# A change to a kernel

A Trainium2 kernel in raw Bass. Each change is traced through the code before it is run; then its result is given, and at the end why.

## The inputs

From the reference program:

~~~python
D_MODEL = 1024
BATCH = 1
SEQ = 512
DEPTH = 1
MEM_LEN = 256
HG_HEADS = 4
HG_DK = 128
HG_DV = 128
HG_WIDTH = HG_HEADS * HG_DV
HG_CHUNK = 64
SG_GROUPS = 4
SG_DIM = 128
SG_WIDTH = SG_GROUPS * SG_DIM
SG_CHUNK = 128
MIX_WIDTH = HG_WIDTH + SG_WIDTH
IN_WIDTH = 4 * HG_WIDTH + 2 * SG_WIDTH
X_HEADS = 4
X_HEAD_DIM = D_MODEL // X_HEADS
D_FF = 2816
ALPHA = (2.0 * DEPTH) ** 0.25
BETA = (8.0 * DEPTH) ** -0.25
LN_EPS = 1e-5
HEAD_DIM = 64
N_Q_HEADS = 8
N_KV_HEADS = 2
Q_PER_KV = N_Q_HEADS // N_KV_HEADS
ATTN_WIDTH = N_Q_HEADS * HEAD_DIM
KV_WIDTH = N_KV_HEADS * HEAD_DIM
ROPE_PAIRS = HEAD_DIM // 4
ROPE_THETA = 10000.0
Q_BLOCK = 128
POOL_WINDOWS = (2, 4, 8, 16)
N_POOL_GROUPS = len(POOL_WINDOWS)
POOL_WIDTH = D_MODEL - ATTN_WIDTH
POOL_GROUP_DIM = POOL_WIDTH // N_POOL_GROUPS
MIX_WIDTH_2 = ATTN_WIDTH + POOL_WIDTH
IN_WIDTH_2 = ATTN_WIDTH + 2 * KV_WIDTH + POOL_WIDTH
D_FF_2 = ((8 * D_MODEL // 3 + 255) // 256) * 256
GRID_W = 64
EPS = 1e-6
def setup_inputs(seed=0):
    out = dict(first_inputs(seed))
    for name, value in second_inputs(seed + 1).items():
        if name != "x":
            out[name + "_2"] = value
    return out
def setup_inputs(seed=0):
    import zlib
    import numpy as np
    out = dict(_drawn_inputs(seed))
    spreads = {}
    factors = {'ln1_b': 4.378,
     'hg_norm_g': 4.742,
     'sg_ln_g': 6.535,
     'sg_ln_b': 8.0,
     'sg_b_s': 4.916,
     'ln2_b': 5.184,
     'mem_ln_g': 8.0,
     'mem_ln_b': 8.0,
     'ln3_b': 5.337,
     'ln4_b': 5.355,
     'q_norm_g_2': 8.0,
     'k_norm_g_2': 8.0,
     'pool_b_2': 5.959,
     'pool_scale_2': 2.829,
     'norm2_g_2': 3.077}
    for name, (base, spread) in spreads.items():
        noise = np.random.default_rng([zlib.crc32(name.encode()), seed]).standard_normal(out[name].shape)
        drawn = base * np.exp(spread * noise) if base else spread * noise
        out[name] = __import__('jax').numpy.asarray(drawn.astype(out[name].dtype))
    for name, factor in factors.items():
        out[name] = (out[name] * factor).astype(out[name].dtype)
    return out
~~~

## The kernel

This version passes the check below. Parts that the changes do not touch are left out, as marked.

~~~python
from contextlib import ExitStack
import numpy as np
import concourse.bass as bass
from concourse import mybir
F32 = mybir.dt.float32
F32R = mybir.dt.float32r
I32 = mybir.dt.int32
ACT = mybir.ActivationFunctionType
ALU = mybir.AluOpType
AX = mybir.AxisListType
P = 128
T = 512
# ... lines 13 to 19 left out
SG = 4
# ... lines 21 to 30 left out
BANKS = 4
# ... lines 32 to 76 left out
def build(nc, A, out):
    ctx = ExitStack()
    with ctx:
# ... lines 80 to 89 left out
        bank = [ctx.enter_context(nc.psum_tensor(f"bank{i}", [P, T], F32)) for i in range(8)]
# ... lines 91 to 140 left out
        mv = take("mv", [P, SG, T])
# ... lines 142 to 212 left out
        class Phase:
            def __init__(self, name, kind, base, K, n, src, width):
                self.name, self.kind, self.base, self.K, self.n, self.src, self.width = name, kind, base, K, n, src, width
        phases, blocks = {}, []
        def add(name, kind, K, n, src, width=P):
            ph = Phase(name, kind, len(blocks), K, n, src, width)
            phases[name] = ph
            blocks.extend((ph, j) for j in range(n))
# ... lines 221 to 235 left out
        add("mk", "lin", KD, KD, lambda j: cols(A["xa_w_k"][0], 0, KD, j))
        add("mv", "lin", KD, KD, lambda j: A["xa_w_v"][0].rearrange("(k p) f -> p k f", p=P)[
            :, 2 * (j % 4):2 * (j % 4) + 2, j // 4 * T:(j // 4 + 1) * T], T)
        add("xq", "lin", KD, KD, lambda j: cols(A["xa_w_q"][0], 0, KD, j))
        add("xo", "lin", KD, KD, lambda j: cols(A["xa_w_o"][0], 0, KD, j))
        add_ffn("f2", A["ffn2_w_gate"][0], A["ffn2_w_up"][0], A["ffn2_w_down"][0])
        add("in2", "lin", KD, 10, lambda j: cols(A["w_in_2"][0], 0, KD, IN2_ORDER[j]))
        add("out2", "lin", KD, KD, lambda j: cols(A["w_out_2"][0], 0, KD, j))
        add_ffn("f3", A["w_gate_2"][0], A["w_up_2"][0], A["w_down_2"][0])
        TILE0 = {"f1": 0, "f2": F // P, "f3": 2 * (F // P)}
        def part_tile0(name):
            return TILE0[name[:2]] + sum(PARTS[:int(name[-1])])
        raw_ready = [sem(f"raw_ready{i}") for i in range(RAW)]
        hi_ready = sem("hi_ready")
        raw_quarter = [sem(f"raw_quarter{i}") for i in range(3)]
        hi_quarter = sem("hi_quarter")
        lo_quarter = sem("lo_quarter_by_pool"), sem("lo_quarter_by_dve")
        lo_pool = sem("lo_by_pool")
        lo_dve = sem("lo_by_dve")
        block_done = sem("block_done")
        hidden_hi = sem("hidden_hi")
        bank_free = sem("bank_free")
        gate_done = sem("gate_done")
        value_done = sem("value_done")
        hidden_ready = sem("hidden_ready")
        act_dve = sem("operand_tile_by_dve")
        act_pool = sem("operand_tile_by_pool")
        square_done = sem("square_done")
        sums_done = sem("sums_done")
        stat_mean = sem("stat_mean")
        stat_sq = sem("stat_sq")
        class Signal:
            def __init__(self, s, base):
                self.sem, self.base = s, base
            def at(self, n):
                return self.sem, self.base + n
        class NormSignals:
            def __init__(self, s, norms=0, operands=0):
                self.first = Signal(s["first_half_product"], 4 * norms)
                self.added = Signal(s["first_half_added"], 4 * norms)
                self.squares = Signal(s["squares"], 12 * norms)
                self.sums = Signal(s["sums"], 10 * norms)
                self.mean = Signal(s["mean"], 2 * norms)
                self.sq = Signal(s["mean_of_squares"], 2 * norms)
                self.mean_sq = Signal(s["mean_squared"], 2 * norms)
                self.var = Signal(s["variance"], 2 * norms)
                self.rstd = Signal(s["rstd"], 2 * norms)
                self.normed = Signal(s["normed"], 16 * norms)
                self.scaled = Signal(s["scaled"], 16 * norms)
                self.hi = Signal(s["operand_hi"], 16 * operands)
                self.lo_pool = Signal(s["operand_lo_by_pool"], 8 * operands)
                self.lo_dve = Signal(s["operand_lo_by_dve"], 8 * operands)
        half_sems = {n: sem(f"half_{n}") for n in (
            "first_half_product", "first_half_added", "squares", "sums", "mean", "mean_of_squares", "mean_squared", "variance",
            "rstd", "normed", "scaled", "operand_hi", "operand_lo_by_pool", "operand_lo_by_dve")}
        rms1_sems = dict(half_sems)
        for n in ("squares", "mean_of_squares", "rstd", "scaled"):
            rms1_sems[n] = sem(f"rms1_{n}")
        HALVED = {"ln1": NormSignals(half_sems), "ln3": NormSignals(half_sems, 1, 1), "ln4": NormSignals(half_sems, 2),
                  "rms1": NormSignals(rms1_sems, 0, 2), "rms2": NormSignals(half_sems, 3, 3)}
        mean_sq = sem("mean_squared")
        var_ready = sem("var_ready")
        rstd_ready = sem("rstd_ready")
        scaled = sem("scaled")
        normed = sem("normed")
        hi_act = sem("hi_act")
        dve_chain = sem("dve_chain")
        act_chain = sem("act_chain")
        pool_chain = sem("pool_chain")
        def linker(eng, s):
            n = [0]
            def link(ins):
                n[0] += 1
                ins.then_inc(s, 1)
                eng.wait_ge(s, n[0])
            return link
        POOL, DVE = 0, 1
        DVE_SPLITS = ("out", "mk", "mv", "xq", "xo", "in2", "out2")
        def lo_owner(b):
            if 0 <= b - phases["in2"].base < 4:
                return POOL
            return DVE if b == 1 or 0 <= b - phases["f3_up0"].base < 2 or b - phases["in"].base in (4, 5, 6) or (b % 2 and blocks[b][0].name in DVE_SPLITS) else POOL
        LO = {}
        for b in range(len(blocks)):
            own = (lo_pool, lo_dve)[lo_owner(b)]
            LO[b] = own, 1 + sum(x[0] is own for x in LO.values())
        def plain(ph, j):
            return ph.base + j
        def freed(ph, j):
            return plain(ph, j) + 1
        def load_block(eng, ph, j):
            b = ph.base + j
            if b >= RAW:
                eng.wait_ge(block_done, b - RAW + 1)
            src = ph.src(j // 2, j % 2) if ph.kind == "up" else ph.src(j)
            dst = wraw[:, b % RAW, 0:ph.K * P].rearrange("p (k f) -> p k f", f=ph.width)
            eng.dma_start(dst, src).then_inc(raw_ready[b % RAW], 16)
        def wait_raw(eng, b):
            eng.wait_ge(raw_ready[b % RAW], 16 * (b // RAW + 1))
        def wait_hi_slot(eng, b):
            if b >= 4:
                eng.wait_ge(block_done, b - 4 + 1)
        def split_hi(eng, b):
            n = blocks[b][0].K * P
            wait_raw(eng, b)
            wait_hi_slot(eng, b)
            eng.copy(whi[:, b % 4, 0:n], wraw[:, b % RAW, 0:n]).then_inc(hi_ready, 1)
        def split_lo(eng, b):
            n = blocks[b][0].K * P
            eng.wait_ge(hi_ready, b + 1)
            eng.tensor_tensor(wlo[:, b % RAW, 0:n], wraw[:, b % RAW, 0:n], whi[:, b % 4, 0:n],
                              ALU.subtract).then_inc(LO[b][0], 1)
        def quarter(p):
            return slice(p * D // 4, (p + 1) * D // 4)
        def load_quarter(eng, ph, b, p):
            dst = wraw[:, b, quarter(p)].rearrange("p (k f) -> p k f", f=ph.width)
            eng.dma_start(dst, ph.src(0, b)[:, 2 * p:2 * p + 2, :]).then_inc(raw_quarter[p] if p < 3 else raw_ready[b], 16)
        def split_quarter_hi(eng, b, p):
            if p < 3:
                eng.wait_ge(raw_quarter[p], 32)
            else:
                eng.wait_ge(raw_ready[b], 16)
            eng.copy(whi[:, b, quarter(p)], wraw[:, b, quarter(p)]).then_inc(hi_quarter if p < 3 else hi_ready, 1)
        def wait_quarter_hi(eng, b, p):
            if p < 3:
                eng.wait_ge(hi_quarter, 2 * p + b + 1)
            else:
                eng.wait_ge(hi_ready, b + 1)
        def split_quarter_lo(eng, b, p):
            wait_quarter_hi(eng, b, p)
            eng.tensor_tensor(wlo[:, b, quarter(p)], wraw[:, b, quarter(p)], whi[:, b, quarter(p)],
                              ALU.subtract).then_inc(lo_quarter[b] if p < 3 else LO[b][0], 1)
        def wait_quarter_lo(eng, b, p):
            if p < 3:
                eng.wait_ge(lo_quarter[b], p + 1)
            else:
                eng.wait_ge(*LO[b])
        def act_weights(eng, b):
            if b >= len(blocks):
                return
            split_hi(eng, b)
        def pool_weights(eng, b):
            if b >= len(blocks):
                return
            if lo_owner(b) == POOL:
                split_lo(eng, b)
        def dve_weights(eng, b):
            if b >= len(blocks):
                return
# ... lines 385 to 394 stand in the diff
        def multiply(eng, ph, j, xhi, xlo, width=T):
            b = ph.base + j
            o = bank_of(ph, j)[:, 0:width]
            eng.wait_ge(hi_ready, b + 1)
            wait_bank(eng, ph, j)
            for k in range(ph.K):
                w = whi[:, b % 4, k * P:(k + 1) * P]
                eng.matmul(o, w, xhi[:, k, :], start=(k == 0), stop=False)
                eng.matmul(o, w, xlo[:, k, :], start=False, stop=False)
            eng.wait_ge(*LO[b])
            for k in range(ph.K):
                mm = eng.matmul(o, wlo[:, b % RAW, k * P:(k + 1) * P], xhi[:, k, :],
                                start=False, stop=(k == ph.K - 1))
            mm.then_inc(block_done, 1)
        def multiply_two(eng, ph, xhi, xlo, width, ready, order=None):
            eng.wait_ge(hi_ready, ph.base + 2)
            for j in range(2):
                wait_bank(eng, ph, j)
                eng.wait_ge(*LO[ph.base + j])
            for n, k in enumerate(order or range(ph.K)):
                hi = HI_OF.get(ph.name.split("_")[0])
                if hi is None:
                    eng.wait_ge(*ready(n))
                else:
                    eng.wait_ge(hi_act, hi + n + 1)
                for j in range(2):
                    b = ph.base + j
                    o = bank_of(ph, j)[:, 0:width]
                    eng.matmul(o, whi[:, b % 4, k * P:(k + 1) * P], xhi[:, k, :], start=(n == 0), stop=False)
                    eng.matmul(o, wlo[:, b % RAW, k * P:(k + 1) * P], xhi[:, k, :], start=False, stop=False)
                eng.wait_ge(*ready(n))
                for j in range(2):
                    b = ph.base + j
                    o = bank_of(ph, j)[:, 0:width]
                    mm = eng.matmul(o, whi[:, b % 4, k * P:(k + 1) * P], xlo[:, k, :], start=False, stop=(n == ph.K - 1))
                    if n == ph.K - 1:
                        mm.then_inc(block_done, 1)
        def multiply_hidden(eng, ph, t0):
            eng.wait_ge(hi_ready, ph.base + 2)
            for j in range(2):
                wait_bank(eng, ph, j)
                eng.wait_ge(*LO[ph.base + j])
            for k in range(ph.K):
                eng.wait_ge(hidden_hi, t0 + k + 1)
                for j in range(2):
                    b, o = ph.base + j, bank_of(ph, j)[:, :]
                    eng.matmul(o, whi[:, b % 4, k * P:(k + 1) * P], hhi[:, k, :], start=(k == 0), stop=False)
                    eng.matmul(o, wlo[:, b % RAW, k * P:(k + 1) * P], hhi[:, k, :], start=False, stop=False)
                eng.wait_ge(hidden_ready, t0 + k + 1)
                for j in range(2):
                    b, o = ph.base + j, bank_of(ph, j)[:, :]
                    mm = eng.matmul(o, whi[:, b % 4, k * P:(k + 1) * P], hlo[:, k, :], start=False, stop=(k == ph.K - 1))
                    if k == ph.K - 1:
                        mm.then_inc(block_done, 1)
        def bank_of(ph, j):
            return bank[bank_number(ph, j)]
        def wait_block(eng, ph, j):
            eng.wait_ge(block_done, plain(ph, j) + 1)
        NORMS = {"ln1": (True, V_LN1G, V_LN1B), "ln2": (True, V_LN2G, V_LN2B),
                 "ln3": (True, V_LN3G, V_LN3B), "ln4": (True, V_LN4G, V_LN4B),
                 "rms1": (False, V_N1, None), "rms2": (False, V_N2, None)}
        MAKERS = {"f1": [DVE] * KD, "out": [POOL, DVE, POOL, DVE, POOL, DVE, DVE, POOL], "xq": [DVE] * KD, "xo": [DVE] * KD, "out2": [DVE] * KD}
        MEAN_BANK = {"ln2": 6}
        SQ_BANK = {"ln2": 7}
        HALF_MEAN = {norm: (4, 6) for norm in ("ln1", "ln3", "ln4")}
        HALF_SQ = {"ln1": (5, 7), "ln3": (5, 7), "ln4": (5, 7), "rms1": (bank_number(phases["in2"], 2), 4), "rms2": (5, 7)}
        HALF_MAKERS = [DVE, POOL] * (KD // 2)
        def mean_half(norm, h):
            return bank[HALF_MEAN[norm][h]][:, COLS[h]]
        def square_half_mean(norm, h):
            return bank[HALF_SQ[norm][h]][:, COLS[h]]
        def square_number(j, h):
            return j + 1 if j < 4 else 4 + 4 * h + j - 3
        def sum_number(j, h):
            return max(j, 1) if j < 4 else 3 + 4 * h + j - 3
        def low_half(norm, h, k):
            own = HALF_MAKERS[k]
            return (HALVED[norm].lo_pool, HALVED[norm].lo_dve)[own].at(
                h * HALF_MAKERS.count(own) + HALF_MAKERS[:k + 1].count(own))
        def mean_of(norm):
            return bank[MEAN_BANK[norm]][:, :]
        def square_mean_of(norm):
            return bank[SQ_BANK[norm]][:, :]
        def scaled_tile(k):
            return scaled_ring[:, k % 4, :]
# ... lines 480 to 563 left out
        s_kxh = sem("memory_keys_hi")
# ... lines 565 to 644 left out
        def in_dst(c):
# ... lines 646 to 648 left out
            return split({IV0: ivt[:, n % 2, :], G0: mg[:, n, :], U0: mu[:, n % SG, :], V0: mv[:, n % SG, :]}[group])
# ... lines 650 to 699 left out
        def _(sp):
# ... lines 701 to 727 left out
            def stream(name):
                ph = phases[name]
                for j in range(4 if ph.base == 0 else 0, ph.n):
# ... lines 731 to 751 left out
            for name in ("mk", "mv", "xq", "xo"):
# ... lines 753 to 780 left out
        def _(act):
            link = linker(act, act_chain)
            def hi_stream(ph, j):
                act_weights(act, ph.base + j + AHEAD)
# ... lines 785 to 929 left out
            def ffn(name, last, once=None):
                for part in range(len(PARTS)):
                    ph = phases[f"{name}_up{part}"]
                    t0 = part_tile0(ph.name)
                    for j in range(ph.n):
                        if j % 2 == 0:
                            silu_gate(ph, j, t0)
                        if j or ph.base == 0 or part:
# ... lines 938 to 961 left out
            def mixer(kind, n):
# ... lines 963 to 993 left out
                elif kind == "gelu":
                    wait_in(act, V0 + n if n < SG else U0 + n - SG)
                    x = mv[:, n, :] if n < SG else mu[:, n - SG, :]
# ... lines 997 to 1052 left out
            def key_hi(j):
                wait_block(act, phases["mk"], j)
                act.activation(kxhi[:, j, :], bank_of(phases["mk"], j)[:, 0:MEM], ACT.Identity, scale=(D // XH) ** -0.5).then_inc(s_kxh, 1)
# ... lines 1056 to 1058 left out
            def value_hi(half):
                wait_block(act, phases["mv"], 4 * half + 3)
                for m in range(MT):
                    act.copy(vxhi[:, m, half * T:(half + 1) * T], bank[2 * half + m][:, :]).then_inc(s_vxh, 1)
            for m in range(2 * KD):
                if 1 <= m <= KD:
                    key_hi(m - 1)
                hi_stream(phases["mk"], m)
# ... lines 1067 to 1108 left out
            layer_norm_halves(phases["xo"], phases["f2_up0"], "ln3")
# ... lines 1110 to 1179 left out
            scale_norm_halves(phases["out2"], phases["f3_up0"], "rms2")
            ffn("f3", None)
        @block.gpsimd
        def _(pool):
            link = linker(pool, pool_chain)
            def lo_stream(ph, j):
                pool_weights(pool, ph.base + j + AHEAD)
            def low(norm, h, k):
                s, at = HALVED[norm], COLS[h]
                if HALF_MAKERS[k] == POOL:
# ... lines 1190 to 1192 left out
            def tail(ph, nx, norm):
                for j in range(6):
                    lo_stream(ph, j)
                if norm == "rms1":
                    lo_stream(ph, 6)
                low(norm, 0, 1)
                if norm != "rms1":
                    lo_stream(ph, 6)
                for k in range(2, KD):
                    low(norm, 0, k)
                lo_stream(ph, 7)
                lo_stream(nx, 0)
                for k in range(KD):
                    low(norm, 1, k)
            def ffn(name, last):
                for part in range(len(PARTS)):
                    ph = phases[f"{name}_up{part}"]
                    for j in range(ph.n):
                        if j or ph.base == 0 or part:
                            lo_stream(ph, j)
# ... lines 1213 to 1216 left out
                    for j in range(KD):
                        lo_stream(ph, j)
# ... lines 1219 to 1237 left out
            for n, tasks in enumerate(plan):
# ... lines 1239 to 1248 left out
                if 0 < n < 23:
                    lo_stream(phases["in"], n)
            for n, k in enumerate(OUT_TILES):
                if by("out", n) == POOL:
                    pool.wait_ge(hi_act, n + 1)
                    pool.tensor_tensor(split(out_lo(k)), mixed(k), split(out_hi(k)), ALU.subtract).then_inc(act_pool, 1)
                if n == 4:
                    lo_stream(phases["in"], 23)
            for j in range(KD):
                lo_stream(phases["out"], j)
# ... lines 1259 to 1262 left out
            for name in ("mk", "mv", "xq"):
                for j in range(KD):
                    lo_stream(phases[name], j)
            tail(phases["xo"], phases["f2_up0"], "ln3")
            ffn("f2", lambda ph: tail(ph, phases["in2"], "rms1"))
            for j in range(1, 10):
                lo_stream(phases["in2"], j)
# ... lines 1270 to 1286 left out
            tail(phases["out2"], phases["f3_up0"], "rms2")
            ffn("f3", None)
        @block.vector
        def _(dve):
            link = linker(dve, dve_chain)
            def lo_stream(ph, j):
                dve_weights(dve, ph.base + j + AHEAD)
# ... lines 1294 to 1341 left out
                s, at = HALVED[norm], COLS[h]
                if h == 0:
                    dve.wait_ge(*s.first.at(j - 3))
                else:
                    wait_block(dve, ph, j)
                i = dve.scalar_tensor_tensor(out=res[:, j, at], in0=res[:, j, at], scalar=scale,
                                             in1=bank_of(ph, j)[:, at], op0=ALU.mult, op1=ALU.add)
                if h == 0:
                    i.then_inc(s.added.sem, 1)
                else:
                    i.then_inc(bank_free, 1)
            def sum_tile(norm, j, h=None):
                s, at = HALVED[norm], slice(0, T) if h is None else COLS[h]
                dve.wait_ge(*s.squares.at(square_number(j, h or 0)))
                if j > 1:
                    dve.wait_ge(*s.sums.at(sum_number(j, h or 0) - 1))
                last = (res[:, 0, at], square[:, 0, at]) if j == 1 else (sum1[:, at], sum2[:, at])
                if NORMS[norm][0]:
                    dve.tensor_tensor(sum1[:, at], last[0], res[:, j, at], ALU.add)
                dve.tensor_tensor(sum2[:, at], last[1], square[:, j % 2, at], ALU.add).then_inc(s.sums.sem, 1)
            def variance(norm, h):
                s, at = HALVED[norm], COLS[h]
                dve.wait_ge(*s.sq.at(h + 1))
                dve.wait_ge(*s.mean_sq.at(h + 1))
                both = square_half_mean(norm, h)
                link(dve.tensor_tensor(both, both, var[:, 0, at], ALU.subtract))
                dve.tensor_scalar(var[:, 1, at], both, 0.0, None, ALU.max).then_inc(s.var.sem, 1)
            def centre(norm, h, k):
                at = COLS[h]
                link(dve.tensor_tensor(res[:, k, at], res[:, k, at], mean_half(norm, h), ALU.subtract))
            def scale_tile(norm, h, k):
                s, at = HALVED[norm], COLS[h]
                dve.wait_ge(*s.rstd.at(h + 1))
                dve.tensor_tensor(res[:, k, at], res[:, k, at], square_half_mean(norm, h), ALU.mult).then_inc(s.scaled.sem, 1)
            def standardise(norm, h, k):
                centre(norm, h, k)
                scale_tile(norm, h, k)
            def rescale(norm, h, k):
                s, at = HALVED[norm], COLS[h]
                dve.wait_ge(*s.rstd.at(h + 1))
                if norm == "rms1":
                    dve.wait_ge(*HALVED["ln4"].normed.at(8 * h + k + 1))
                if k >= 4:
                    dve.wait_ge(*low_half(norm, h, k - 4))
                dve.scalar_tensor_tensor(out=scaled_tile(k)[:, at], in0=res[:, k, at], scalar=vcol(NORMS[norm][1] + k),
                                         in1=square_half_mean(norm, h), op0=ALU.mult, op1=ALU.mult).then_inc(s.scaled.sem, 1)
            def low(norm, h, k):
                s, at = HALVED[norm], COLS[h]
                if HALF_MAKERS[k] == DVE:
                    dve.wait_ge(*(s.normed if norm in ("ln1", "ln3") else s.hi).at(8 * h + k + 1))
                    src = res[:, k, at] if norm in ("ln1", "ln3") else scaled_tile(k)[:, at]
                    dve.tensor_tensor(alo[:, k, at], src, ahi[:, k, at], ALU.subtract).then_inc(s.lo_dve.sem, 1)
            def tail(ph, norm, alpha):
                for j in range(4):
                    if j >= 2:
                        sum_tile(norm, j - 1)
                    add_res(ph, j, alpha)
                    lo_stream(ph, j)
                sum_tile(norm, 3)
                add_half(ph, norm, 4, 0, alpha)
                lo_stream(ph, 4)
                for j in range(5, KD):
                    sum_tile(norm, j - 1, 0) if j > 4 else None
                    add_half(ph, norm, j, 0, alpha)
                sum_tile(norm, KD - 1, 0)
                add_half(ph, norm, 4, 1, alpha)
                sum_tile(norm, 4, 1)
                if norm != "rms2":
                    lo_stream(ph, 5)
            def layer_norm_halves(ph, nx, norm, alpha):
                tail(ph, norm, alpha)
                variance(norm, 0)
                centre(norm, 0, 0)
                centre(norm, 0, 1)
                scale_tile(norm, 0, 0)
                scale_tile(norm, 0, 1)
                add_half(ph, norm, 5, 1, alpha)
                lo_stream(ph, 6)
                standardise(norm, 0, 2)
                low(norm, 0, 0)
                sum_tile(norm, 5, 1)
                standardise(norm, 0, 3)
                standardise(norm, 0, 4)
                add_half(ph, norm, 6, 1, alpha)
                lo_stream(ph, 7)
                low(norm, 0, 2)
                standardise(norm, 0, 5)
                sum_tile(norm, 6, 1)
                standardise(norm, 0, 6)
                add_half(ph, norm, 7, 1, alpha)
                standardise(norm, 0, 7)
                low(norm, 0, 4)
                low(norm, 0, 6)
                lo_stream(nx, 0)
                variance(norm, 1)
                centre(norm, 1, 0)
                centre(norm, 1, 1)
                scale_tile(norm, 1, 0)
                scale_tile(norm, 1, 1)
                for k in range(2, KD):
                    standardise(norm, 1, k)
                    low(norm, 1, k - 2)
                low(norm, 1, 6)
            def scale_norm_halves(ph, nx, norm, alpha):
                tail(ph, norm, alpha)
                rescale(norm, 0, 0)
                rescale(norm, 0, 1)
                low(norm, 0, 0)
                lo_stream(ph, 5)
                add_half(ph, norm, 5, 1, alpha)
                rescale(norm, 0, 2)
                sum_tile(norm, 5, 1)
                rescale(norm, 0, 3)
                lo_stream(ph, 6)
                low(norm, 0, 2)
                add_half(ph, norm, 6, 1, alpha)
                lo_stream(ph, 7)
                rescale(norm, 0, 4)
                sum_tile(norm, 6, 1)
                rescale(norm, 0, 5)
                low(norm, 0, 4)
                add_half(ph, norm, 7, 1, alpha)
                rescale(norm, 0, 6)
                rescale(norm, 0, 7)
                low(norm, 0, 6)
                lo_stream(nx, 0)
                for k in range(KD):
                    rescale(norm, 1, k)
                    if k:
                        low(norm, 1, k - 1)
                low(norm, 1, KD - 1)
            def two_norms_halves(ph, nx, alpha):
                tail(ph, "ln4", alpha)
                variance("ln4", 0)
                centre("ln4", 0, 0)
                centre("ln4", 0, 1)
                scale_tile("ln4", 0, 0)
                scale_tile("ln4", 0, 1)
                add_half(ph, "ln4", 5, 1, alpha)
                standardise("ln4", 0, 2)
                sum_tile("ln4", 5, 1)
                standardise("ln4", 0, 3)
                standardise("ln4", 0, 4)
                add_half(ph, "ln4", 6, 1, alpha)
                standardise("ln4", 0, 5)
                sum_tile("ln4", 6, 1)
                standardise("ln4", 0, 6)
                add_half(ph, "ln4", 7, 1, alpha)
                standardise("ln4", 0, 7)
                variance("ln4", 1)
                centre("ln4", 1, 0)
                centre("ln4", 1, 1)
                scale_tile("ln4", 1, 0)
                scale_tile("ln4", 1, 1)
                for k in range(KD):
                    rescale("rms1", 0, k)
                    if k >= 1:
                        low("rms1", 0, k - 1)
                for k in range(2, KD):
# ... lines 1501 to 1505 left out
            def ffn(name, alpha, scale, last, once=None):
                for part in range(len(PARTS)):
                    ph = phases[f"{name}_up{part}"]
                    t0 = part_tile0(ph.name)
                    for j in range(ph.n):
                        if j % 2:
                            hidden(ph, j, t0, scale)
                        if j or ph.base == 0 or part:
                            lo_stream(ph, j)
# ... lines 1515 to 1520 left out
                    for j in range(KD):
                        add_res(ph, j, alpha if part == 0 else 1.0)
                        lo_stream(ph, j)
# ... lines 1524 to 1588 left out
            def mixer(kind, n):
# ... lines 1590 to 1659 left out
                elif kind == "bias":
                    dve.wait_ge(s_sm, n + 1)
                    dve.scalar_tensor_tensor(out=mv[:, n, :].rearrange("p (n f) -> p n f", f=P),
# ... lines 1663 to 1670 left out
                elif kind == "spatial":
                    dve.wait_ge(s_gv, 4 + n + 1)
                    dve.wait_ge(s_so, n + 1)
                    dve.tensor_tensor(mu[:, n, :], mu[:, n, :], mv[:, n, :], ALU.mult).then_inc(s_mul, 1)
# ... lines 1675 to 1679 left out
            for n, tasks in enumerate(plan):
# ... lines 1681 to 1684 left out
                if n == 23:
                    lo_stream(phases["in"], 22)
# ... lines 1687 to 1692 left out
                if 0 < n < 22:
                    lo_stream(phases["in"], n)
# ... lines 1695 to 1700 left out
            lo_stream(phases["in"], 23)
            for j in range(KD):
                add_sums(j - 1)
                add_res(phases["out"], j, ALPHA)
                lo_stream(phases["out"], j)
# ... lines 1706 to 1726 left out
            for j in range(KD):
                dve.wait_ge(s_kxh, j + 1)
                dve.scalar_tensor_tensor(out=kxlo[:, j, :], in0=bank_of(phases["mk"], j)[:, 0:MEM], scalar=(D // XH) ** -0.5,
                                         in1=kxhi[:, j, :], op0=ALU.mult, op1=ALU.subtract).then_inc(bank_free, 1)
                lo_stream(phases["mk"], j)
# ... lines 1732 to 1738 left out
            for j in range(KD):
                lo_stream(phases["mv"], j)
# ... lines 1741 to 1768 left out
            for j in range(KD):
                dve.wait_ge(s_qxh, j + 1)
                dve.tensor_tensor(qxlo[:, j, :], bank_of(phases["xq"], j)[:, :], qxhi[:, j, :], ALU.subtract).then_inc(bank_free, 1)
                lo_stream(phases["xq"], j)
# ... lines 1773 to 1790 left out
            layer_norm_halves(phases["xo"], phases["f2_up0"], "ln3", ALPHA)
# ... lines 1792 to 1810 left out
                    dve.wait_ge(s_rope, 32)
                    dve.wait_ge(s_hrot, j + 1)
                    if j:
                        dve.wait_ge(s_hr, j)
                    link(dve.tensor_tensor(r3[:, :], bank[6 + j % 2][:, :], rope[:, 1, :], ALU.mult))
                    link(dve.tensor_tensor(x, x, rope[:, 0, :], ALU.mult))
                    dve.tensor_tensor(x, x, r3[:, :], ALU.add).then_inc(s_hr, 1)
                elif kind == "take_v":
                    dve.wait_ge(s_svT, 1)
                    dve.tensor_copy(sv[:, :, 1:5:2, :], bank[7][:, :].rearrange("p (n g f) -> p n g f", g=2, f=HD)).then_inc(s_dupc, 1)
                elif kind == "take_k":
                    for g in range(2):
                        dve.wait_ge(s_kh, g + 1)
                        dve.tensor_tensor(klo[:, g, :], bank[DUP_BANK[g]][:, :], khi[:, g, :], ALU.subtract).then_inc(s_dupc, 1)
                elif kind == "stack":
                    for n in range(2):
                        own, other = slice(HD * n, HD * n + HD), slice(HD * (1 - n), HD * (1 - n) + HD)
                        dve.wait_ge(s_sth, 2 * (j - 1) + n + 1)
                        dve.tensor_tensor(sst[other, 2 * (j - 1) + n, :], x[own, :], sst[own, 2 * (j - 1) + n, :],
                                          ALU.subtract).then_inc(s_stl, 1)
            for j, tasks in enumerate(plan2):
                for task in tasks:
                    prepare(*task)
                wait_block(dve, phases["in2"], j)
                if j == 6:
                    link(dve.memset(sv[:, :, 0:5:2, :], 1.0))
                    link(dve.memset(su[:, :, 0:8], 0.0))
                    link(dve.memset(su[:, :, 8 + T:16 + T], 0.0))
                dve.tensor_copy(in2_dst(j), bank_of(phases["in2"], j)[:, :]).then_inc(bank_free, 1)
                if j:
                    lo_stream(phases["in2"], j)
            def take_transposed(h, st):
                dve.wait_ge(s_pT, 2 * XH + TT * h + st + 1)
                if h >= 2:
                    dve.wait_ge(s_pv, 2 * XH + h - 1)
                dve.tensor_copy(psT[:, h % 2, st, :], bank[3][:, :]).then_inc(s_pcd, 1)
            def divide(h):
                own, other = rows_of(h)
                dve.wait_ge(s_si, h + 1)
                dve.tensor_tensor(ao[own, (h // 2) % 2, :], bank[6 + h % 2][own, :], rinv[own, h % 2, :], ALU.mult).then_inc(s_pn, 1)
            def attended_lo(h):
                if h % 2:
                    dve.wait_ge(s_ah, 2 * XH + h // 2 + 1)
                    dve.tensor_tensor(alo[:, h // 2, :], ao[:, (h // 2) % 2, :], ahi[:, h // 2, :],
                                      ALU.subtract).then_inc(act_dve, 1)
            for h in range(QH):
                self_max(h + 1, 0)
                self_max(h + 1, 1)
                take_transposed(h, 0)
                if h >= 2:
                    divide(h - 2)
                self_max(h + 1, 2)
                self_max(h + 1, 3)
                if 0 <= h - POOL_AT - 1 < 4:
                    n = h - POOL_AT - 1
                    g = POOL_ORDER[n]
                    dve.wait_ge(s_pmm, n + 1)
                    if n >= 2:
                        dve.wait_ge(*operand("out2", OUT2_TILES.index(4 + POOL_ORDER[n - 2])))
                    dve.tensor_scalar(po[:, n % 2, :], bank[5][:, :], vcol(V_POOLB + g), vcol(V_POOLS + g),
                                      ALU.add, ALU.mult).then_inc(s_py, 1)
                if 0 <= h - POOL_AT - 2 < 4:
                    n = h - POOL_AT - 2
                    dve.wait_ge(s_pyh, n + 1)
                    g = POOL_ORDER[n]
                    dve.tensor_tensor(alo[:, 4 + g, :], po[:, n % 2, :], ahi[:, 4 + g, :], ALU.subtract).then_inc(act_dve, 1)
                if h >= 2:
                    attended_lo(h - 2)
            divide(QH - 2)
            divide(QH - 1)
            attended_lo(QH - 1)
            scale_norm_halves(phases["out2"], phases["f3_up0"], "rms2", 1.0)
            ffn("f3", 1.0, 1.0, None)
        @block.tensor
        def _(pe):
            def linear(name, ready=None, xhi=ahi, xlo=alo, width=T, after=None, order=None, n=KD):
                ph = phases[name]
                multiply_two(pe, ph, xhi, xlo, width, ready or made(name), order=order)
                for j in range(n):
                    if j >= 2:
                        multiply(pe, ph, j, xhi, xlo, width)
                    if j >= 1 and after:
                        after(j)
            def made(layer):
                return lambda k: operand(layer, k)
            def stats(norm):
                pe.wait_ge(sums_done, SUM_STEPS)
                pe.matmul(mean_of(norm), mats[:, C_MEAN, :], sum1[:, :], start=True, stop=True).then_inc(stat_mean, 1)
                pe.matmul(square_mean_of(norm), mats[:, C_MEAN, :], sum2[:, :], start=True, stop=True).then_inc(stat_sq, 1)
            def half_stats(ph, norm, h):
                s, at, last = HALVED[norm], COLS[h], KD - 1
                pe.wait_ge(*s.sums.at(sum_number(last - h, h)))
                if NORMS[norm][0]:
                    i = pe.matmul(mean_half(norm, h), mats[:, C_MEAN, :], sum1[:, at], start=True, stop=(h == 0))
                    if h:
                        pe.wait_ge(bank_free, freed(ph, last))
                        i = pe.matmul(mean_half(norm, h), mats[:, C_MEAN, :], res[:, last, at], start=False, stop=True)
                    i.then_inc(s.mean.sem, 1)
                i = pe.matmul(square_half_mean(norm, h), mats[:, C_MEAN, :], sum2[:, at], start=True, stop=(h == 0))
                if h:
                    pe.wait_ge(*s.squares.at(square_number(last, h)))
                    i = pe.matmul(square_half_mean(norm, h), mats[:, C_MEAN, :], square[:, last % 2, at], start=False, stop=True)
                i.then_inc(s.sq.sem, 1)
            def multiply_half(ph, j, h, xhi, xlo):
                b, at = ph.base + j, COLS[h]
                o = bank_of(ph, j)[:, at]
                pe.wait_ge(hi_ready, b + 1)
                for k in range(ph.K):
                    w = whi[:, b % 4, k * P:(k + 1) * P]
                    pe.matmul(o, w, xhi[:, k, at], start=(k == 0), stop=False)
                    pe.matmul(o, w, xlo[:, k, at], start=False, stop=False)
                pe.wait_ge(*LO[b])
                for k in range(ph.K):
                    mm = pe.matmul(o, wlo[:, b % RAW, k * P:(k + 1) * P], xhi[:, k, at],
                                   start=False, stop=(k == ph.K - 1))
                return mm
            def tail(ph, norm, xhi, xlo):
                s = HALVED[norm]
                for j in range(4, KD):
                    wait_bank(pe, ph, j)
                    multiply_half(ph, j, 0, xhi, xlo).then_inc(s.first.sem, 1)
                for j in range(4, KD):
                    pe.wait_ge(*s.added.at(j - 3))
                    multiply_half(ph, j, 1, xhi, xlo).then_inc(block_done, 1)
                    if j == 4:
                        half_stats(ph, norm, 0)
            def pair_half(nx, norm, h, between=None):
                s, at = HALVED[norm], COLS[h]
                pe.wait_ge(hi_ready, nx.base + 2)
                for j in range(2):
                    if h == 0:
                        wait_bank(pe, nx, j)
                    pe.wait_ge(*LO[nx.base + j])
                for k in range(KD):
                    if between:
                        between(k)
                    pe.wait_ge(*s.hi.at(8 * h + k + 1))
                    for j in range(2):
                        b, o = nx.base + j, bank_of(nx, j)[:, at]
                        pe.matmul(o, whi[:, b % 4, k * P:(k + 1) * P], ahi[:, k, at], start=(k == 0), stop=False)
                        pe.matmul(o, wlo[:, b % RAW, k * P:(k + 1) * P], ahi[:, k, at], start=False, stop=False)
                    pe.wait_ge(*low_half(norm, h, k))
                    for j in range(2):
                        b, o = nx.base + j, bank_of(nx, j)[:, at]
                        mm = pe.matmul(o, whi[:, b % 4, k * P:(k + 1) * P], alo[:, k, at], start=False, stop=(k == KD - 1))
                        if h and k == KD - 1:
                            mm.then_inc(block_done, 1)
            STATS_AT = 3
            def head(nx, norm, between, middle=None):
                pair_half(nx, norm, 0, between)
                wait_bank(pe, nx, 2)
                multiply_half(nx, 2, 0, ahi, alo)
                if middle:
                    middle()
                wait_bank(pe, nx, 3)
# ... lines 1966 to 1969 left out
            def one_norm(ph, nx, norm, xhi, xlo):
                tail(ph, norm, xhi, xlo)
# ... lines 1972 to 1990 left out
            def ffn(name, last, once=None):
                for part in range(len(PARTS)):
                    ph = phases[f"{name}_up{part}"]
                    if ph.base == 0:
                        first_blocks(ph)
                    for j in range(0 if part else 2 if ph.base == 0 else 4, ph.n):
                        multiply(pe, ph, j, ahi, alo)
# ... lines 1998 to 2002 left out
                    if last and part == len(PARTS) - 1:
                        for j in range(2, 4):
                            multiply(pe, ph, j, hhi, hlo)
                        last(ph)
                        return
                    for j in range(1, KD):
                        if j >= 2:
                            multiply(pe, ph, j, hhi, hlo)
# ... lines 2011 to 2088 left out
            def mixer(kind, n):
# ... lines 2090 to 2137 left out
                elif kind == "turn":
# ... lines 2139 to 2143 left out
                    four(bank[SPATIAL_BANK[n]], mv[:, n, :], s_gvT)
# ... lines 2145 to 2156 left out
            for n, tasks in enumerate(plan):
                if n >= 4:
                    multiply(pe, ph, n, ahi, alo)
# ... lines 2160 to 2170 left out
            linear("out", xhi=Tiles(out_hi), xlo=Tiles(out_lo), after=turn_memory, order=OUT_TILES)
# ... lines 2172 to 2175 left out
            linear("mk", lambda k: (s_ml, k + 1), mhi, mlo, MEM, after=stats_ln2)
            def multiply_values():
                ph = phases["mv"]
                for j in range(KD):
                    b, half = ph.base + j, j // 4
                    pe.wait_ge(hi_ready, b + 1)
                    if j % 4 == 0:
                        pe.wait_ge(bank_free, freed(phases["mk"], 4 + 2 * half + 1))
# ... lines 2184 to 2219 left out
            def cross_attend(h):
                pe.wait_ge(s_pcd, 2 * h + 2)
                if h == 0:
                    pe.wait_ge(bank_free, freed(phases["mv"], KD - 1))
# ... lines 2224 to 2251 left out
            one_norm(phases["xo"], phases["f2_up0"], "ln3", ahi, alo)
# ... lines 2253 to 2288 left out
            for j, tasks in enumerate(plan2):
                if j >= 4:
                    multiply(pe, phases["in2"], j, ahi, alo)
# ... lines 2292 to 2340 left out
            linear("out2", order=OUT2_TILES, n=4)
            one_norm(phases["out2"], phases["f3_up0"], "rms2", ahi, alo)
# ... lines 2343 to 2356 left out
~~~

## The check

Each version is built for the chip and then run in the instruction-level simulator with its race detector on. The run must end, and the outputs must be finite and agree with the reference within bounds. A version can fail by a data race, a semaphore race, a deadlock, NaN or inf, wrong values, a read of memory that it has not written, or a refusal by the build. The simulator fills memory that was never written with NaN and refuses most reads of bytes that still belong to an earlier tile. The race detector takes semaphore waits and drains, with what follows from them, as order. Queue order serves between TensorE's matmuls and transposes, except in the row-tile case below; on another engine it does not order a compute instruction's write after an earlier compute instruction's read, whatever the distance. It also counts as data races, when nothing orders them, two engines on one PSUM bank and 32-partition quadrant, reads included; two matmuls from different row tiles of one tiling mode into one bank and quadrant; and two Pool instructions in which different Q7 cores both read or both write the same 16 partitions, the cores being counted from each operand's start partition. A wait on an engine's compute instruction covers its earlier compute instructions. Most reads of SBUF or PSUM bytes last written under another tensor's name are refused, padding included.

## Change 1, to the kernel above

~~~diff
--- before.py
+++ after.py
@@ -385,10 +385,10 @@
             if lo_owner(b) == DVE:
                 split_lo(eng, b)
         def bank_number(ph, j):
-            return plain(ph, j % 2 if ph.name == "in" and j >= 4 else j + 2 if ph.name == "out" else j) % BANKS
+            return plain(ph, j % 2 if ph.name == "in" and j >= 4 else j + 2 if ph.name in ("out", "mk") else j) % BANKS
         def wait_bank(eng, ph, j):
             last = plain(ph, j) - BANKS
-            if ph.name == "in" and j >= 6 or ph.name == "mk" and j < 2:
+            if ph.name == "in" and j >= 6 or ph.name == "mv" and j < 2:
                 last = plain(ph, j - 2)
             if last >= 0:
                 eng.wait_ge(bank_free, last + 1)
~~~

### Trace

1. The diff, hunk by hunk.
 - `bank_number`: phase "mk" now uses `j + 2`, as "out" does. This alters which of `bank[0..3]` each `mk` product uses. `multiply`, `multiply_two`, `key_hi` and the DVE `kxlo` read follow through `bank_of`.
 - `wait_bank`: the special case `last = plain(ph, j - 2)` moves from "mk" j < 2 to "mv" j < 2. It touches only the threshold on `bank_free`. No shape, buffer or semaphore is added.

2. Base of the phases modulo 4. F is 2816, so `F // P` is 22 tiles. Up blocks come as gate and value pairs (`ph.src(j // 2, j % 2)`), 44 in all, and each down part has 8. Thus "in" should start at a multiple of 4. "in" has 24 blocks (the last streamed is 23), and "out", "mk" and "mv" have 8 each, so all four bases are 0 modulo 4. The `add` lines for the earlier phases are left out. The fixed reads `bank[2 * half + m]`, examined in step 5, agree with this alignment.

3. Banks by hand.
 - out: j = 0..7 gives 2,3,0,1,2,3,0,1, unchanged.
 - mk before: 0,1,2,3,0,1,2,3.
 - mk after: 2,3,0,1,2,3,0,1.
 The last two products, mk6 and mk7, move from banks 2 and 3 to banks 0 and 1. mk4 and mk5 move to banks 2 and 3.

4. Do the first mk products reuse their banks safely? mk0 goes to bank 2 and now waits for `plain(mk,0) - 4`, which is out4, the last user of bank 2. mk1 in bank 3 waits for out5, its last user. mk2 in bank 0 waits for out6, and mk3 in bank 1 for out7, both the true previous users. A middle trip, mk5 in bank 3, waits for mk1, also bank 3. mk7 in bank 1 waits for mk3, also bank 1. Each wait reads `eng.wait_ge(bank_free, last + 1)`, and that closes the question inside the mk phase. The readers `key_hi` and `kxlo` both use `bank_of(phases["mk"], j)`, so they read where the product was written.

5. What takes banks 0 and 1 next? The values are not placed by `bank_number`: ACT reads them by `act.copy(vxhi[:, m, ...], bank[2 * half + m][:, :])`. With MEM = 256 there are two row tiles, so half 0 is in banks 0 and 1, and half 1 in banks 2 and 3. The guard in `multiply_values` is
 `if j % 4 == 0: pe.wait_ge(bank_free, freed(phases["mk"], 4 + 2 * half + 1))`.
 At j = 0 it waits until mk5 is freed. At j = 4 it waits until mk7 is freed. Before the change, mk4 and mk5 were the last users of banks 0 and 1, so the first wait matched. After it, banks 0 and 1 hold mk6 and mk7, whose release raises `bank_free` one and two steps past the awaited value.

6. Does another wait ahead of the mv0 product cover the mk6 and mk7 reads?
 - `pe.wait_ge(hi_ready, b + 1)` at mv0 is met by ACT's split of block mk.base + 8. ACT issues this at m = 8 - AHEAD in its loop. `key_hi(7)` comes at m = 8, so for any positive AHEAD the split precedes that read. `wait_hi_slot` for the block asks only that mk4's product be done.
 - ACT's wait says nothing of DVE, whose `kxlo` read of `bank_of(mk, j)` is the last reader and carries the `bank_free` increment.
 - The low part of mv0 has an even block number, so Pool makes it after `hi_ready` and `wait_raw`; it waits on no `kxlo`.
 - `block_done` for mk7 comes from TensorE itself and orders no reader of the bank.
 So after mk7 TensorE may begin mv0 while DVE or ACT still reads mk7 in bank 1, or mk6 in bank 0.

7. Might the `wait_bank` edit help? For mv0 it would give last = mk6, for mv1 mk7, matching the new placement. But the printed opening of `multiply_values` carries its own guard and no `wait_bank` before it. The matmul lines that follow are left out, so a further wait there cannot be seen. Even a per-block wait at mv0 would name mk6 only, while mv0 holds key rows for both row tiles and so writes bank 1 as well, where mk7 sits.

8. Half 1: banks 2 and 3 were last used by mk4 and mk5, and the wait for mk7 at j = 4 is more than enough. The next phase, xq0, goes to bank 0 and is untouched by the edit. `stats_ln2` uses banks 6 and 7 (`MEAN_BANK`, `SQ_BANK`), so it does not meet the new mk banks. `turn_memory` is left out.

9. Weighing. The finding is the unordered overwrite of banks 0 and 1 by the first value products against the mk6 and mk7 reads. The Trainium skill's PSUM page says accesses by two engines to one bank and quadrant must be semaphore-guarded, and that the chip does not arbitrate them. Missing order suffices for the race detector whatever the timing. Corrupted keys would be a later symptom. No new cycle of waits appears, since the awaited counts are all reached. The forecast is a PSUM data race between TensorE and the readers of mk6 and mk7.

Verdict before the run: it fails with a data race (chance of passing: 5 in 100).

### Result

The version failed with a data race.

~~~text
PsumBankConflict: PSUM bank conflict (core 0): PE WRITE(bank0) and the earlier Activation READ(bank0) both use PSUM bank 0, partitions 0-31, and nothing orders them: the earlier instruction is Activation instruction #345 and engine PE is only synchronized with Activation instructions through #341.
Prior Instruction I-1621 : ACT Activation wait:S[block_done]>=107 out=[dt.float32r@kxhi_106_set+1536:[[2048, 128], [1, 256]]] in=[dt.float32@bank0_set:[[512, 128], [1, 256]], 0, 0.0625, 0] func=ActivationFunctionType.Identity  update:S[memory_keys_hi]++1
Current Instruction I-9870 :  PE Matmult wait:S[bank_free]>=106 out=[dt.float32@bank0_set:[[512, 128], [1, 512]]] in=[dt.float32r@whi_55_set:[[4096, 128], [1, 512]], dt.float32r@mhi_103_set:[[2048, 128], [1, 128]]] start_tensor_calc=True stop_tensor_calc=False tile_size=(128, 128) tile_position=(0, 0) 
~~~

## Trying a fix

Steps 5 and 6 found this fault: Activation I-1621, waiting for `block_done` 107, is the `mk6` read of bank 0; TensorE I-9870, with `bank_free` 106, is the first value product, released by `mk5`. Both value halves need `mk7`'s release, count 108.

~~~diff
--- before.py
+++ after.py
@@ -2181,5 +2181,5 @@
                     pe.wait_ge(hi_ready, b + 1)
                     if j % 4 == 0:
-                        pe.wait_ge(bank_free, freed(phases["mk"], 4 + 2 * half + 1))
+                        pe.wait_ge(bank_free, freed(phases["mk"], KD - 1))
                     for n in range(2):
                         k, w = 2 * (j % 4) + n, whi[:, b % 4, n * T:(n + 1) * T]
~~~

At count 108 DVE has finished `kxlo` for `mk7`. Each `kxlo` follows `key_hi` through `s_kxh`, so both readers of banks 0 and 1 are ordered before `mv0`; the half 1 threshold is unchanged. The new risk is a cycle, since `mv0` now waits for `key_hi(7)`. ACT's splits before it need only `mk` products if `AHEAD` is at most 4, which is likely. Left-out users of banks 2 and 3 remain a small risk. Chance of passing: 91 in 100.

The patched version passed the check.

The run confirms that waiting for `mk7` removes the race and brings no deadlock; the patched version was not run on a chip. It cures the fault and keeps the rotation, giving up overlap of `mv0` with the last key reads. "Both value halves need" is false: half 1 needs only `mk5`, count 106. The "mv" case in `wait_bank` is not proven: no printed line calls it for "mv". The bound of 4 on `AHEAD` follows from `wait_hi_slot`; that `AHEAD` keeps to it was a guess at a left-out line.

## Why change 1 failed

The check's rule decides: two engines on one PSUM bank and quadrant need an order. Before the change banks 0 and 1 ended with mk4 and mk5, so the guard of half 0 in `multiply_values` covered their last readers; the rotation moved those users and left the guard alone.

A chip is exposed too. The PSUM page says overlapping accesses raise `PSUM_COLLISION` and give wrong reads. Even without overlap, the value product may replace mk6 before ACT or DVE has read it.

The trace in hindsight. Step 5 decided it: the guard awaits mk5, while banks 0 and 1 now hold mk6 and mk7. Recounted, two details are false, and neither bears on the verdict. Step 6 has Pool make the low part after `wait_raw`, but `split_lo` waits only on `hi_ready`; `wait_raw` is in `split_hi`. Step 7 says that mv0 holds key rows for both row tiles, but its block holds value weights (`xa_w_v`) for two contraction tiles; it writes banks 0 and 1 because both row tiles of the memory are multiplied by it. Step 2's alignment rested on left-out `add` lines; base 100 confirms it. Step 6 tested `hi_ready` against `key_hi(7)` only; for `key_hi(6)` at m = 7 the split at m = 8 - AHEAD precedes it only if AHEAD is at least 2, and AHEAD is not printed. Step 7 left open a further wait in the left-out lines; the message settles that none orders mk6's ACT read. The races on mk7 and on the DVE reads follow from the printed waits but are not named by the message. Step 8 holds: half 1 already waited for more than it needs, and the patched version passed with that count unchanged.

To carry over. When a change rotates a phase's PSUM banks, recompute the last user of each bank for the next phase too, and compare it with every hand-written release count and fixed bank index there that does not go through the shared bank function.
